# A change to a kernel

A Trainium2 kernel in raw Bass. Each change is traced through the code before it is run; then its result is given, and at the end why.

## The inputs

From the reference program:

~~~python
D_MODEL = 1024
BATCH = 1
SEQ = 512
DEPTH = 2
DEC_BATCH = 1
DEC_SEQ = 64
PAST_LEN = 256
CHUNK = 64
Q_BLOCK = 128
N_EVEN = (DEPTH + 1) // 2
N_ODD = DEPTH // 2
DEEP_ALPHA = (2.0 * DEPTH) ** 0.25
DEEP_BETA = (8.0 * DEPTH) ** -0.25
EPS = 1e-6
D_FF = 2816
GDN_H = 4
GDN_DK = 128
GDN_DV = 128
GDN_CONV = 4
GDN_QKV = GDN_H * (2 * GDN_DK + GDN_DV)
MLA_H = 4
MLA_NOPE = 128
MLA_ROPE = 64
MLA_V = 128
MLA_Q_LORA = 256
MLA_KV_LORA = 128
MLA_SCALE = (MLA_NOPE + MLA_ROPE) ** -0.5
ROPE_THETA = 10000.0
OFF_Z = GDN_QKV
OFF_B = OFF_Z + GDN_H * GDN_DV
OFF_A = OFF_B + GDN_H
OFF_QA = OFF_A + GDN_H
OFF_KVA = OFF_QA + MLA_Q_LORA
IN_COLS = OFF_KVA + MLA_KV_LORA + MLA_ROPE
MIX_OUT = GDN_H * GDN_DV + MLA_H * MLA_V
S5_M = 16
S5_G = D_MODEL // S5_M
S5_P = 64
kernel_name = 'hybrid_streaming_gdn_mla_s5'
~~~

The reference program's inputs, by name, type and shape:

~~~text
x_prompt: float32 [1, 512, 1024]
x_sample: float32 [1, 64, 1024]
c_prompt: float32 [1, 1024]
c_sample: float32 [1, 1024]
cache_mla_latent: float32 [1, 1, 256, 128]
cache_mla_krope: float32 [1, 1, 256, 64]
state_gdn: float32 [1, 1, 4, 128, 128]
state_gdn_conv: float32 [1, 1, 3, 1536]
state_s5_re: float32 [1, 1, 64, 64]
state_s5_im: float32 [1, 1, 64, 64]
w_ada: float32 [2, 1024, 9216]
b_ada: float32 [2, 9216]
ln_g: float32 [2, 3, 1024]
ln_b: float32 [2, 3, 1024]
w_ff_in: float32 [2, 2, 1024, 5632]
w_ff_out: float32 [2, 2, 2816, 1024]
w_mix_in: float32 [1, 1024, 2504]
gdn_conv_w: float32 [1, 4, 1536]
gdn_a_log: float32 [1, 4]
gdn_dt_bias: float32 [1, 4]
gdn_norm_w: float32 [1, 128]
mla_q_norm: float32 [1, 256]
mla_w_q_b: float32 [1, 256, 768]
mla_kv_norm: float32 [1, 128]
mla_w_kv_b: float32 [1, 128, 1024]
w_mix_out: float32 [1, 1024, 1024]
s5_lambda_re: float32 [1, 64, 64]
s5_lambda_im: float32 [1, 64, 64]
s5_log_dt: float32 [1, 64]
s5_b_re: float32 [1, 64, 64, 16]
s5_b_im: float32 [1, 64, 64, 16]
s5_c_re: float32 [1, 64, 16, 64]
s5_c_im: float32 [1, 64, 16, 64]
s5_d: float32 [1, 1024]
s5_w_glu: float32 [1, 1024, 1024]
s5_w_out: float32 [1, 1024, 1024]
~~~

## The kernel

This version passes the check below. Parts that the changes do not touch are left out, as marked.

~~~python
from contextlib import ExitStack
import numpy as np
import concourse.bass as bass
from concourse import mybir
F32 = mybir.dt.float32
F32R = mybir.dt.float32r
ALU = mybir.AluOpType
ACT = mybir.ActivationFunctionType
AX = mybir.AxisListType
P = 128
D = 1024
KD = D // P
# ... lines 13 to 64 left out
N_CONST = 7 + 1
# ... lines 66 to 71 left out
        self.eng, self.sem, self.n = eng, sem, 0
# ... lines 73 to 76 left out
def trunk(nc, i, o):
    stack = ExitStack()
    sem = lambda name: stack.enter_context(nc.semaphore(name))
# ... lines 80 to 86 left out
        def __init__(self, at, end):
            self.at, self.end = at, end
        def __call__(self, name, shape, dt=F32):
            words = 1
            for s in shape[1:]:
                words *= s
            t = nc.alloc_sbuf_tensor_at(name, shape, dt, offset=self.at)
            self.at += -(-words * 4 // 32) * 32
            assert self.at <= self.end, (name, self.at, self.end)
            return t
    x = Region(X0, U0)("x", [P, KD, TOKENS])
    ru = Region(U0, A0)
    u_hi, u_lo = (ru(n, [P, KD, TOKENS], F32R) for n in ("u_hi", "u_lo"))
    ra = Region(A0, W0)
    h_hi, h_lo = (ra(n, [P, HS, TOKENS], F32R) for n in ("h_hi", "h_lo"))
    rw = Region(W0, E0)
    w_raw = rw("w_raw", [P, NS, BLOCK])
    w_lo = nc.alloc_sbuf_tensor_at("w_lo", [P, NS, BLOCK], F32R, offset=W0)
    w_hi = rw("w_hi", [P, NS, BLOCK], F32R)
    re = Region(E0, TOP)
    ident = re("ident", [P, P])
    mean_w = re("mean_w", [P, P])
    masks = re("masks", [P, 7, P])
    swap = re("swap", [P, 3, P])
    onecol = re("onecol", [P, 32])
    mod = re("mod", [P, 3 * NMOD, KD, 2])
    c_col = re("c_col", [P, KD, 2])
    b_ada = re("b_ada_sb", [P, 3 * NMOD, KD])
    u_scale, u_shift, res_gate = (re(n, [P, NMOD, KD, 2]) for n in ("u_scale", "u_shift", "res_gate"))
    ln_g, ln_b = (re(n, [P, NMOD, KD]) for n in ("ln_g_sb", "ln_b_sb"))
    cols = re("cols", [P, NCOLS])
    sqrt_table = re("sqrt_table", [P, 1])
    E1 = re.at
    rt = Region(E1, TOP)
    sg, hf = (rt(n, [P, 2, TOKENS]) for n in ("sg", "hf"))
    c_act = rt("c_act", [P, 2, D])
    ada_w = rt("ada_w", [P, 2, 2, D])
    ada_out = rt("ada_out", [P, 2, D])
    uf = nc.alloc_sbuf_tensor_at("uf", [P, KD, TOKENS], F32, offset=A0)
    u_f32 = nc.alloc_sbuf_tensor_at("u_f32", [P, KD, TOKENS], F32, offset=U0 + KD * TOKENS * 4)
    def ln_scratch(n, at):
        hi = A0 + at * TOKENS * 4
        lo = hi + HS * TOKENS * 4
        return (nc.alloc_sbuf_tensor_at(f"sq{n}", [P, SQ, HALF], F32, offset=hi),
                nc.alloc_sbuf_tensor_at(f"ln_std{n}", [P, 2, HALF], F32, offset=lo),
                nc.alloc_sbuf_tensor_at(f"ln_rstd{n}", [P, 2, HALF], F32, offset=lo + TOKENS * 4))
    ln_tail = ln_scratch("_tail", SEGS[1][1])
    ln_front = (nc.alloc_sbuf_tensor_at("sq_front", [P, SQ, HALF], F32, offset=A0),
                nc.alloc_sbuf_tensor_at("ln_std_front", [P, 2, HALF], F32, offset=A0 + 2 * TOKENS * 4),
                nc.alloc_sbuf_tensor_at("ln_rstd_front", [P, 2, HALF], F32, offset=A0 + 3 * TOKENS * 4))
    def ln_tiles(n):
        return ln_front if n == 4 else ln_tail
    sum_tail = nc.alloc_sbuf_tensor_at("sum_tail", [P, TOKENS], F32, offset=A0 + SEGS[1][1] * TOKENS * 4)
    sum_front = nc.alloc_sbuf_tensor_at("sum_front", [P, TOKENS], F32, offset=A0)
    def tile_sum(n):
        return sum_front if n == 4 else sum_tail
    ada_w0 = nc.alloc_sbuf_tensor_at("ada_w0", [P, KD, KD, P], F32, offset=U0)
    ada_w1 = nc.alloc_sbuf_tensor_at("ada_w1", [P, KD, D], F32, offset=A0)
    ps = nc.alloc_psum_tensor("ps", [P, 8, 512], F32)
    def pair(n, width=HALF):
        return ps[:, 2 * n:2 * n + 2, 0:width]
    s_in = sem("conditioning_loaded")
    s_in2 = sem("conditioning_loaded_again")
    s_cst = sem("constants_loaded")
# ... lines 151 to 156 stand in the diff
    s_mod0 = sem("first_modulation_row_summed")
    s_mod1 = sem("second_modulation_row_summed")
    s_raw = [sem(f"weight_block_loaded_{n}") for n in range(NS)]
    s_whi = sem("weight_hi_ready")
    s_wlo = sem("weight_lo_ready")
    s_blk = sem("block_product_done")
    s_bh = sem("first_half_product_done")
    s_ra = sem("first_half_residual_ready")
    s_evac = sem("block_banks_free")
    s_sg = sem("silu_ready")
    s_hh = sem("hidden_hi_ready")
    s_hl = sem("hidden_ready")
    s_ts = sem("ln_tile_sum_ready")
    s_mean = sem("ln_mean_ready")
    s_cen = sem("ln_centred")
    s_sq = sem("ln_square_ready")
    s_var = sem("ln_square_summed")
    s_std = sem("ln_std_ready")
    s_ri = sem("ln_reciprocal_ready")
    s_rs = sem("ln_reciprocal_spread")
    s_nrm = sem("ln_normed")
    s_uf = sem("u_prompt_modulated")
    s_us = sem("u_sample_modulated")
    s_sv = sem("u_scales_ready")
    s_uhi = sem("u_hi_ready")
    s_up = sem("u_ready")
    s_x = sem("x_ready")
    s_dve = sem("vector_step")
    s_act = sem("scalar_step")
    s_out = sem("outputs_stored")
    first = {}
    n = 0
    for name, count in STREAM:
        first[name] = n
        n += count
    n_blocks = n
    done = lambda name: first[name] + dict(STREAM)[name]
    WIDTH = []
# ... lines 195 to 203 stand in the diff
    def split_hi(act, g):
        if g >= n_blocks:
            return
        act.wait_ge(s_raw[g % NS], 16 * (g // NS + 1))
        act.activation(w_hi[:, g % NS, 0:WIDTH[g]], w_raw[:, g % NS, 0:WIDTH[g]], ACT.Copy).then_inc(s_whi, 1)
    def split_lo(dve, g):
        if g >= n_blocks:
            return
        dve.wait_ge(s_raw[g % NS], 16 * (g // NS + 1))
        dve.wait_ge(s_whi, g + 1)
        dve.tensor_tensor(w_lo[:, g % NS, 0:WIDTH[g]], w_raw[:, g % NS, 0:WIDTH[g]],
                          w_hi[:, g % NS, 0:WIDTH[g]].bitcast(F32), ALU.subtract).then_inc(s_wlo, 1)
    def three(pe, out, wh, wl, mh, ml, start, stop):
        m = None
        for n_, (w, mv) in enumerate(((wh, mh), (wh, ml), (wl, mh))):
            for a in range(2):
                m = pe.matmul(out[:, a, :], w, mv[:, a, :], start=start and n_ == 0, stop=stop and n_ == 2)
        return m
    def three_half(pe, out, wh, wl, mh, ml, start, stop):
        m = None
        for n_, (w, mv) in enumerate(((wh, mh), (wh, ml), (wl, mh))):
            m = pe.matmul(out, w, mv, start=start and n_ == 0, stop=stop and n_ == 2)
        return m
    def weights(g, tiles, kk):
        return [w[:, g % NS, 0:kk * tiles * P].rearrange("p (k m c) -> p k m c", k=kk, m=tiles) for w in (w_hi, w_lo)]
    def keep_warm(pe, bank_, count):
        w = w_hi[:, first["mla"] % NS, :]
        for _ in range(count):
            pe.matmul(ps[:, bank_, :], w[:, 0:P], w[:, P:P + 512], start=True, stop=True)
    def tile_of(t):
        return t if callable(t) else (lambda k: t[:, k, :])
    def product(pe, name, b, tiles, kk, mov_hi, mov_lo, ready=None):
        g, hi, lo = first[name] + b, tile_of(mov_hi), tile_of(mov_lo)
        wh, wl = weights(g, tiles, kk)
        pe.wait_ge(s_wlo, g + 1)
        if g >= 2:
            pe.wait_ge(s_evac, g - 1)
        for m_ in range(tiles):
            for k in range(kk):
                if ready is not None and m_ == 0:
                    ready(k)
                mm = three(pe, pair(2 * (b % 2) + m_), wh[:, k, m_, :], wl[:, k, m_, :],
                           halves(hi(k)), halves(lo(k)), k == 0, k == kk - 1)
        mm.then_inc(s_blk, 1)
    def half_step(pe, g, b, tiles, kk, hi, lo, a, k):
        wh, wl = weights(g, tiles, kk)
        for m_ in range(tiles):
            mm = three_half(pe, pair(2 * (b % 2) + m_)[:, a, :], wh[:, k, m_, :], wl[:, k, m_, :],
                            halves(hi(k))[:, a, :], halves(lo(k))[:, a, :], k == 0, k == kk - 1)
        return mm
    def head(pe, name, n):
        g, hi, lo = first[name], tile_of(u_hi), tile_of(u_lo)
        pe.wait_ge(s_wlo, g + 1)
        if n:
            pe.wait_ge(s_ra, 2 * n)
        for k in range(KD):
            wait_u_half(pe, n, 0, k)
            half_step(pe, g, 0, 2, KD, hi, lo, 0, k)
            if n and k == 1:
                late_mean(pe, n - 1, 1)
        if n:
            square_sums(pe, n - 1, 1)
        pe.wait_ge(s_wlo, g + 2)
        for k in range(KD):
            if n and k == 3:
                rstd_spread(pe, n - 1, 1)
            half_step(pe, g + 1, 1, 2, KD, hi, lo, 0, k)
        for b in range(2):
            for k in range(KD):
                if b == 0:
                    wait_u_half(pe, n, 1, k)
                mm = half_step(pe, g + b, b, 2, KD, hi, lo, 1, k)
            mm.then_inc(s_blk, 1)
    def tail(pe, name, n, kk, mov_hi, mov_lo):
        g, hi, lo = first[name] + KD - 2, tile_of(mov_hi), tile_of(mov_lo)
        for b in range(2):
            pe.wait_ge(s_wlo, g + b + 1)
            pe.wait_ge(s_evac, g + b - 1)
            if b:
                mean_of_sum(pe, n, 1)
            for k in range(kk):
                mm = half_step(pe, g + b, b, 1, kk, hi, lo, 0, k)
            mm.then_inc(s_bh, 1)
        mean_of_sum(pe, n, 0)
        squares = {5: (0,), 6: (1,), 7: (2,), 8: (3, 4), 9: (5,), 10: (6, 7)}
        for b in range(2):
            for k in range(kk):
                step = b * kk + k
                if step == 2:
                    late_mean(pe, n, 0)
                for t in squares.get(step, ()):
                    square_sum(pe, n, 0, t)
                if step == 14:
                    rstd_spread(pe, n, 0)
                mm = half_step(pe, g + b, b, 1, kk, hi, lo, 1, k)
            mm.then_inc(s_blk, 1)
    def out_tensor(pe, name, n, kk, mov_hi, mov_lo, ready=None):
        for b in range(KD - 2):
            product(pe, name, b, 1, kk, mov_hi, mov_lo, ready if b == 0 else None)
        tail(pe, name, n, kk, mov_hi, mov_lo)
# ... lines 304 to 310 stand in the diff
        for s, (j0, n) in enumerate(SEGS):
            name = f"in{f}{s}"
            if s == 0:
                head(pe, name, n_ln)
            for b in range(0 if s else 2, n):
                product(pe, name, b, 2, KD, u_hi, u_lo)
            h0 = FT * f + j0
            hidden = lambda k: pe.wait_ge(s_hl, h0 + (n - 2 if k == 0 else n)) if k in (0, n - 2) else None
            if s == 0:
                for b in range(KD):
                    product(pe, f"out{f}{s}", b, 1, n, h_hi, h_lo, hidden if b == 0 else None)
            else:
                out_tensor(pe, f"out{f}{s}", n_ln, n, h_hi, h_lo, hidden)
    def ffn_scalar(act, f):
        for s, (j0, n) in enumerate(SEGS):
            g0 = first[f"in{f}{s}"]
            for b in range(n):
                split_hi(act, g0 + b + 2)
                act.wait_ge(s_blk, g0 + b + 1)
                act.activation(halves(sg[:, b % 2, :]), pair(2 * (b % 2)), ACT.Silu).then_inc(s_sg, 1)
            g1 = first[f"out{f}{s}"]
            stages = s5_parameter_stages_scalar(act)[f"out{f}{s}"] if f == 2 else {}
            for b in range(KD if s == 0 else KD - 2):
                split_hi(act, g1 + b + 2)
                if b in stages:
                    stages[b]()
        ln_scalar(act, f"out{f}1", (0, 2, 3, 5)[f])
    def ffn_vector(dve, f):
        site = (0, 2, 3, 5)[f]
        stages = s5_parameter_stages_vector(dve) if f == 2 else {}
        for s, (j0, n) in enumerate(SEGS):
            g0, h0 = first[f"in{f}{s}"], FT * f + j0
            for b in range(n):
                split_lo(dve, g0 + b + 2)
                dve.wait_ge(s_sg, h0 + b + 1)
                dve.tensor_tensor(halves(hf[:, b % 2, :]), pair(2 * (b % 2) + 1), halves(sg[:, b % 2, :]),
                                  ALU.mult).then_inc(s_evac, 1)
                dve.wait_ge(s_evac, g0 + b + 1)
                dve.tensor_copy(h_hi[:, b, :], hf[:, b % 2, :]).then_inc(s_hh, 1)
                dve.wait_ge(s_hh, h0 + b + 1)
                dve.tensor_tensor(h_lo[:, b, :], hf[:, b % 2, :], h_hi[:, b, :].bitcast(F32),
                                  ALU.subtract).then_inc(s_hl, 1)
                dve.wait_ge(s_hl, h0 + b + 1)
                if (f, s) in ADA_IN:
                    ada_unit(dve, ADA_IN[f, s], b // 2, b % 2)
                if (f, s) == (2, 1):
                    stages["in21"][b]()
            if s == 0:
                gate_vector(dve, site)
                for b in range(KD):
                    split_lo(dve, first[f"out{f}0"] + b + 2)
                    residual(dve, f"out{f}0", site, b)
                    if f == 0:
                        ada_unit(dve, SEGS[0][1], b // 2, b % 2)
                    if f == 2 and b in stages["out20"]:
                        stages["out20"][b]()
        out_vector(dve, f"out{f}1", site, stages.get("out21", {}))
    def residual_part(dve, site, b, lo, hi, st):
        a = lo // HALF
        return dve.scalar_tensor_tensor(out=x[:, b, lo:hi], in0=pair(2 * (b % 2))[:, a, lo - a * HALF:hi - a * HALF],
                                        scalar=res_gate[:, site, b, st:st + 1], in1=x[:, b, lo:hi], op0=ALU.mult,
                                        op1=ALU.add)
    def residual(dve, name, site, b):
        dve.wait_ge(s_blk, first[name] + b + 1)
# ... lines 375 to 472 left out
        if a:
            eng.wait_ge(s_us, KD * n + k + 1)
    nth = lambda n: n - (n > 4)
    def u_gpsimd(pool, n):
        for a in range(2):
            for k in range(KD):
                pool.wait_ge(s_uhi, ln_count(nth(n), a, k))
                pool.tensor_tensor(half(u_lo, k, a), half(u_f32, k, a), half(u_hi, k, a).bitcast(F32),
                                   ALU.subtract).then_inc(s_up, 1)
    def sum_gpsimd(pool, n):
        for b in range(1, KD - 2):
            pool.wait_ge(s_evac, first[LN_NAMES[n]] + b + 1)
            if b >= 2:
                pool.wait_ge(s_ts, SUM_STEPS * n + b - 1)
            pool.tensor_tensor(tile_sum(n)[:, :], x[:, 0, :] if b == 1 else tile_sum(n)[:, :], x[:, b, :],
                               ALU.add).then_inc(s_ts, 1)
        pool.wait_ge(s_ra, 2 * n + 1)
        pool.wait_ge(s_ts, SUM_STEPS * n + SUM_STEPS - 1)
        pool.tensor_tensor(tile_sum(n)[:, 0:HALF], tile_sum(n)[:, 0:HALF], half(x, KD - 2, 0),
                           ALU.add).then_inc(s_ts, 1)
    def wait_u_half(eng, n, a, k):
        eng.wait_ge(s_up, ln_count(nth(n), a, k))
    def wait_u(eng, n):
        wait_u_half(eng, n, 1, KD - 1)
    def ln_vector(dve, name, n):
        g_next = done(name)
        ln_std, ln_rstd = ln_tiles(n)[1:]
        if n < NMOD - 1:
            scale_vector(dve, n + 1)
        dve.wait_ge(s_bh, 2 * n + 1)
        residual_part(dve, n, KD - 2, 0, HALF, 0).then_inc(s_ra, 1)
        dve.wait_ge(s_bh, 2 * n + 2)
        residual_part(dve, n, KD - 1, 0, HALF, 0).then_inc(s_ra, 1)
        for a in range(2):
            dve.wait_ge(s_mean, 2 * n + a + 1)
            for k in range(KD):
                dve.tensor_tensor(half(x, k, a), half(x, k, a), pair(1)[:, a, :], ALU.subtract).then_inc(s_cen, 1)
            split_lo(dve, g_next + a)
            dve.wait_ge(s_std, 2 * n + a + 1)
            dve.reciprocal(ln_rstd[:, a, 0:QW], ln_std[:, a, 0:QW]).then_inc(s_ri, 1)
            dve.wait_ge(s_sq, ln_count(n, a, KD - 1))
            dve.wait_ge(s_cen, ln_count(n, a, KD - 1))
            dve.wait_ge(s_rs, 2 * n + a + 1)
            for k in range(KD):
                if a == 0 and k == KD - 2:
                    for b in range(KD - 2, KD):
                        dve.wait_ge(s_blk, first[name] + b + 1)
                        residual_second_half(dve, n, b)
                dve.tensor_tensor(half(x, k, a), half(x, k, a), spread_rstd(a), ALU.mult).then_inc(s_nrm, 1)
                if a and n < NMOD - 1 and k:
                    u_sample(dve, n + 1, k - 1)
        if n == NMOD - 1:
            return
        u_sample(dve, n + 1, KD - 1)
        wait_modulated(dve, n + 1)
        dve.wait_ge(s_nrm, ln_count(n, 1, KD - 1))
        for k in range(KD):
            dve.tensor_scalar(x[:, k, :], x[:, k, :], ln_g[:, n, k:k + 1], ln_b[:, n, k:k + 1],
                              ALU.mult, ALU.add).then_inc(s_x, 1)
        dve.wait_ge(s_x, KD * (n + 1))
    def ada_product(dve, w, t, st, n):
        flat = mod[:, :, :, :].rearrange("p c k b -> p (c k) b")
        ts = slice(t, t + 1) if isinstance(t, int) else bass.ds(t, 1)
        return dve.scalar_tensor_tensor(out=ada_out[:, n % 2, :], in0=w, scalar=1.0, in1=c_act[:, st, :],
# ... lines 537 to 552 stand in the diff
            for r in range(2):
                if not fresh:
                    pool.wait_ge(s_ada_t, 8 * v + 4 * r - 4)
                t = KD + 4 * v + 2 * r
                ts = slice(t, t + 2) if isinstance(v, int) else bass.ds(t, 2)
                pool.dma_start(ada_w[:, r, :, :], i["w_ada"][:, ts, :]).then_inc(s_ada_w[r], 16)
        if part == 0:
            body(u0 // 2, u0 == 0)
            return
        with pool.Fori(u0 // 2 + 1, u1 // 2) as v:
            body(v)
    def ada_unit(dve, u0, i_, r):
        dve.wait_ge(s_ada_w[r], 16 * (u0 // 2 + 1) + 16 * i_)
        for n in range(4):
            done_ = 4 * (u0 + r) + n - 1 + 8 * i_
            if not isinstance(i_, int) or done_ > 0:
                dve.wait_ge(s_ada_t, done_)
# ... lines 570 to 576 stand in the diff
            for k in range(KD):
                mm = pe.matmul(ps[:, 0, 2 * m_:2 * m_ + 2], ada_w0[:, m_, k, :], c_col[:, k, :],
                               start=k == 0, stop=k == KD - 1)
        mm.then_inc(s_mod0, 1)
    def with_bias(dve, c, src):
        bias = b_ada[:, c, :].rearrange("p (k b) -> p k b", b=1).broadcast_to([P, KD, 2])
        return dve.tensor_tensor(mod[:, c, :, :], src, bias, ALU.add)
    def ada_vector_first(dve):
        dve.wait_ge(s_ada_c, 1)
        for t in range(KD):
            if t % 2 == 0:
                dve.wait_ge(s_w1[t // 2], 16)
            for st in range(2):
                n = 2 * t + st
                if n >= 2:
                    dve.wait_ge(s_mod1, n - 1)
                ada_product(dve, ada_w1[:, t, :], KD + t, st, n).then_inc(s_mod1, 1)
        dve.wait_ge(s_mod1, 2 * KD)
        dve.wait_ge(s_cst, 16 * N_CONST)
        dve.wait_ge(s_mod0, 1)
        with_bias(dve, 0, ps[:, 0, 0:2 * KD].rearrange("p (k b) -> p k b", b=2))
    def gate_vector(dve, n):
        dve.wait_ge(s_ada_t, 2 * KD * (3 * n + 1))
        chains["dve"].step(with_bias(dve, 3 * n + 2, mod[:, 3 * n + 2, :, :]))
        w = 1.0 if n % 3 == 1 else 0.5
        chains["dve"].step(dve.tensor_scalar(res_gate[:, n, :, :], mod[:, 3 * n + 2, :, :], 1.0, w / ALPHA,
                                             ALU.add, ALU.mult))
    def scale_vector(dve, n):
        link = chains["dve"].step
        shift, scale = mod[:, 3 * n, :, :], mod[:, 3 * n + 1, :, :]
        if n:
            dve.wait_ge(s_ada_t, 2 * KD * 3 * n)
            with_bias(dve, 3 * n, shift)
        link(with_bias(dve, 3 * n + 1, scale))
        if n == 0:
            dve.tensor_scalar(u_scale[:, 0, :, :], scale, 1.0, None, ALU.add)
            link(dve.tensor_copy(u_shift[:, 0, :, :], shift))
            dve.nop().then_inc(s_sv, 1)
            return
        g = ln_g[:, n - 1, :].rearrange("p (k b) -> p k b", b=1).broadcast_to([P, KD, 2])
        b = ln_b[:, n - 1, :].rearrange("p (k b) -> p k b", b=1).broadcast_to([P, KD, 2])
        link(dve.tensor_scalar(scale, scale, 1.0, None, ALU.add))
        dve.tensor_tensor(u_scale[:, n, :, :], scale, g, ALU.mult)
        link(dve.tensor_tensor(u_shift[:, n, :, :], scale, b, ALU.mult))
        dve.tensor_tensor(u_shift[:, n, :, :], u_shift[:, n, :, :], shift, ALU.add).then_inc(s_sv, 1)
    ra = Region(A0, W0)
    xp = ra("xp", [P, QT, PADW])
    zg = ra("zg", [P, HEADS, TOKENS])
    qa = ra("qa", [P, 2, TOKENS])
    KV0 = ra.at
    kvraw = ra("kvraw", [P, TOKENS])
    misc = ra("misc", [P, TOKENS])
    ckv = ra("ckv", [P, KPAD])
    RM0 = ra.at
    rows_b = Region(RM0, W0)
    rm, rn = (rows_b(n, [P, TOKENS]) for n in ("rm", "rn"))
    rd = Region(A0, A0 + 20480)
    kd = rd("kd", [P, 5 * HEADS, P])
    uv = rd("uv", [P, 5 * HEADS, P])
    rr = Region(A0 + 20480, A0 + QT * PADW * 4)
    rows, t1, gcum = (rr(n, [P, TOKENS]) for n in ("rows", "t1", "gcum"))
    rt2 = Region(E1, TOP)
    qkv = rt2("qkv", [P, QT, TOKENS])
    ctmp = rt2("ctmp", [P, 2, PADW])
# ... lines 641 to 700 left out
    s_ct = sem("frame_columns_turned")
    s_col = sem("frame_columns_ready")
# ... lines 703 to 726 left out
    def mix_sync(sp):
        stream_load(sp, "mix_in", lambda b: i["w_mix_in"][b, :, :])
        stream_load(sp, "mla", lambda b: (i["w_q_b"], i["w_kv_b"])[b])
        stream_load(sp, "mix_out", lambda b: i["w_mix_out"][b, :, :])
# ... lines 731 to 782 left out
    def mix_in_scalar(act):
        def evacuate(src, t):
            act.activation(xp[:, t:t + 1, 3:3 + HALF], src[:, 0:1, :], ACT.Copy)
            act.activation(xp[:, t:t + 1, 3 + HALF:3 + SEQ], src[:, 1:2, 0:SEQ - HALF], ACT.Copy)
            return act.activation(xp[:, t:t + 1, SEQ + 6:PADW], src[:, 1:2, SEQ - HALF:HALF], ACT.Copy)
        def conv_silu(t):
            act.wait_ge(s_conv, 4 * t + 4)
            act.activation(qkv[:, t, 0:SEQ], ctmp[:, t % 2, 0:SEQ], ACT.Silu)
            act.activation(qkv[:, t, SEQ:TOKENS], ctmp[:, t % 2, SEQ + 3:SEQ + 3 + DEC],
                           ACT.Silu).then_inc(s_qkv, 1)
# ... lines 793 to 983 left out
    def norms_vector(dve):
        dve.wait_ge(s_ct, 1)
        dve.tensor_copy(ctok[:, 0:4, :], ps[:, 0, :].rearrange("p (b c) -> p b c", b=4))
        dve.tensor_copy(ctok[0:64, 4, :], ps[0:64, 1, 0:P]).then_inc(s_col, 1)
        dve.wait_ge(s_ru, 10)
        dve.wait_ge(s_col, 1)
# ... lines 990 to 996 left out
    def bank(n_, rows_=P, width=P):
# ... lines 998 to 1007 left out
    def gdn_tensor(pe):
# ... lines 1009 to 1077 left out
        pe.wait_ge(s_col, 1)
# ... lines 1079 to 1100 left out
    def gdn_scalar(act):
# ... lines 1102 to 1116 left out
        act.wait_ge(s_col, 1)
# ... lines 1118 to 1300 left out
    def scan_scalar(act):
        act.activation(zg[:, :, :], zg[:, :, :], ACT.Silu).then_inc(s_zs, 1)
# ... lines 1303 to 1393 left out
    def mla_tensor(pe):
# ... lines 1395 to 1425 left out
        for n_, (w, src) in enumerate(((swap[:, 0, :], qr[:, 0, :]), (swap[:, 0, :], qr[:, 1, :]),
                                       (swap[0:64, 1, :], misc[0:64, :]), (swap[0:64, 2, :], misc[0:64, :]))):
            for a in range(2):
                mm = pe.matmul(pair(n_)[:, a, :], w, halves(src)[:, a, :], start=True, stop=True)
# ... lines 1430 to 1467 left out
    def mla_scalar(act):
# ... lines 1469 to 1485 left out
        for n in range(NU + 3):
# ... lines 1487 to 1493 left out
            if 2 <= n < NU + 2:
                u = n - 2
                h, q0, nq, k0, nk = UNITS[u]
                act.wait_ge(s_tp, u + 1)
                if u >= 2:
                    act.wait_ge(s_pv, u - 1)
                full = nk // P
                src = ps[:, 2 + u % 2, :].rearrange("p (t c) -> p t c", c=P)
                ins = act.activation(ppt[:, u % 2, 0:full, 0:nq], src[:, 0:full, 0:nq], ACT.Copy)
                if nk % P:
                    ins = act.activation(ppt[0:nk % P, u % 2, full, 0:nq], src[0:nk % P, full, 0:nq], ACT.Copy)
                ins.then_inc(s_pc, 1)
            if n >= 3 and n % 4 == 2:
                h, q0, nq, k0, nk = UNITS[n - 3]
                gi = (n - 3) // 4
                act.wait_ge(s_pv, n - 2)
                act.activation(u_hi[:, 4:8, q0:q0 + nq],
                               ps[:, 4 + gi % 2, 0:HEADS * nq].rearrange("p (h t) -> p h t", h=HEADS),
                               ACT.Copy).then_inc(s_oh, 1)
    def mla_vector(dve):
        link = chains["dve"].step
        split_lo(dve, g_mla + 2)
        split_lo(dve, g_mla + 3)
        dve.wait_ge(s_rope, 32)
        for j in range(2):
            dve.wait_ge(s_rp, j + 1)
            link(dve.tensor_tensor(halves(rtmp[:, :]), pair(j), halves(rope[:, 1, :]), ALU.mult))
            link(dve.tensor_tensor(qr[:, j, :], qr[:, j, :], rope[:, 0, :], ALU.mult))
            dve.tensor_tensor(qr[:, j, :], qr[:, j, :], rtmp[:, :], ALU.add).then_inc(s_kr, 1)
            dve.wait_ge(s_kr, j + 1)
        dve.wait_ge(s_rp, 4)
        link(dve.tensor_tensor(halves(kr[:, 0:TOKENS]), pair(2), halves(rope[:, 0, :]), ALU.mult))
        link(dve.tensor_tensor(halves(rtmp[:, :]), pair(3), halves(rope[:, 1, :]), ALU.mult))
        dve.tensor_tensor(kr[:, 0:TOKENS], kr[:, 0:TOKENS], rtmp[:, :], ALU.add).then_inc(s_kr, 1)
        for n in range(NU + 3):
            if n < NU:
                h, q0, nq, k0, nk = UNITS[n]
                dve.wait_ge(s_sc, n + 1)
                if q0 < SEQ:
                    link(dve.memset(score(n, CH, nk - CH, nk), -1e30))
                link(dve.tensor_reduce(sm[0:nq, 0, n:n + 1], score(n, nq, 0, nk), AX.X, ALU.max))
                dve.tensor_scalar(sm[0:nq, 1, n:n + 1], sm[0:nq, 0, n:n + 1], -MLA_SCALE, None,
                                  ALU.mult).then_inc(s_mx, 1)
            if 1 <= n <= NU:
                u = n - 1
                h, q0, nq, k0, nk = UNITS[u]
                dve.wait_ge(s_sx, u + 1)
                link(dve.reciprocal(sm[0:nq, 3, u:u + 1], sm[0:nq, 2, u:u + 1]))
                dve.tensor_scalar(pp[0:nq, u % 3, 0:nk], pp[0:nq, u % 3, 0:nk], sm[0:nq, 3, u:u + 1], None,
                                  ALU.mult).then_inc(s_pn, 1)
            if n >= 3 and n % 4 == 2:
                h, q0, nq, k0, nk = UNITS[n - 3]
                gi = (n - 3) // 4
                dve.wait_ge(s_oh, 4 + gi + 1)
                dve.tensor_tensor(u_lo[:, 4:8, q0:q0 + nq],
                                  ps[:, 4 + gi % 2, 0:HEADS * nq].rearrange("p (h t) -> p h t", h=HEADS),
                                  u_hi[:, 4:8, q0:q0 + nq].bitcast(F32), ALU.subtract).then_inc(s_ol, 1)
    def mix_tensor(pe):
        mix_in_tensor(pe)
        gdn_tensor(pe)
        scan_tensor(pe)
        mla_tensor(pe)
        pe.wait_ge(s_ol, 9)
        out_tensor(pe, "mix_out", 1, KD, u_hi, u_lo)
    def out_scalar(act, name, n):
# ... lines 1559 to 1565 stand in the diff
        mix_in_scalar(act)
        gdn_scalar(act)
        scan_scalar(act)
        onorm_scalar(act)
        mla_scalar(act)
        out_scalar(act, "mix_out", 1)
    def mix_vector(dve):
        dve.wait_ge(s_ada_t, 4 * UNITS0)
        mix_in_vector(dve)
        gdn_vector(dve)
        scan_vector(dve)
        onorm_vector(dve)
        mla_vector(dve)
        gate_vector(dve, 1)
        out_vector(dve, "mix_out", 1)
        dve.wait_ge(s_out, 96)
    rp = Region(U0, A0)
    rot = rp("rot", [P, 2, PAIRS, NC])
    rho = rp("rho", [P, PAIRS, NC])
    bp = rp("bp", [P, 2, PAIRS, 32])
    S_SLOT = (first["glu"] + 2) % NS
    u3 = nc.alloc_sbuf_tensor_at("u3", [P, 2, 8, P], F32, offset=W0 + S_SLOT * BLOCK * 4)
    y3 = nc.alloc_sbuf_tensor_at("y3", [P, 2, SUB, P], F32, offset=W0 + (NS + S_SLOT) * BLOCK * 4)
    SQ0 = A0 + SEGS[1][1] * TOKENS * 4
    u2 = Region(A0 + KD * TOKENS * 4, SQ0)("u2", [P, 2, 8, NC])
    rq = Region(A0 + HS * TOKENS * 4, SQ0 + HS * TOKENS * 4)
    eb = rq("eb", [P, 2, 2, 4, P])
    tz = [rq(f"tz{n}", [P, 8, P]) for n in range(2)]
    ta, tb = (rq(n, [P, 4, NC]) for n in ("ta", "tb"))
    rl = Region(SQ0 + HS * TOKENS * 4, W0)
    bz, zz = (rl(n, [P, 2, 4, NC]) for n in ("bz", "zz"))
    rs = Region(E1, E1 + 4 * TOKENS * 4)
    be = rs("be", [P, 2, 2, 4, P])
    rz = Region(E1 + 4 * TOKENS * 4, TOP)
    par = rz("par", [P, 5, PAIRS])
    sc = rz("sc", [P, 9, PAIRS])
    ah = rz("ah", [P, 2, PAIRS])
    steps = rz("steps", [P, 17 + NC])
    d_skip = rz("d_skip", [P, KD])
    d_diag = rz("d_diag", [P, KD, 16])
    bb = rz("bb", [P, 2, PAIRS, 16])
    MAT = 2 * 4 * (SUB + 1) * 16 * 4
    WM1 = rz.at
    pw = rz("pw", [P, 2, PAIRS, SUB + 1])
    c_par = rz("c_par", [P, 2, PAIRS, 16])
    pa, pb = (rz(n, [P, 4 * 9 * 16]) for n in ("pa", "pb"))
    WM0 = rz.at
    wm_new = rz("wm_new", [P, 2, 4, SUB + 1, 16])
    WM2 = rz.at
    rz.at += MAT
    be_new = nc.alloc_sbuf_tensor_at("be_new", [P, 2, 4, P], F32, offset=WM2)
    wm = [nc.alloc_sbuf_tensor_at(f"wm{n}", [P, 2, 4, SUB + 1, 16], F32, offset=at) for n, at in enumerate((WM0, WM1, WM2))]
    xx = rz("xx", [P, 2, 2, 4, NC + 1])
    fin = rz("fin", [P, 2, 2, PAIRS])
    LAG0 = (SUB - 1) * 16
    hst = rz("hst", [P, LAG0 + P])
    b_par = nc.alloc_sbuf_tensor_at("b_par", [P, 2, PAIRS, 16], F32, offset=WM0)
    ang = nc.alloc_sbuf_tensor_at("ang", [P, PAIRS * (SUB + 1)], F32, offset=WM2)
    rnd = nc.alloc_sbuf_tensor_at("rnd", [P, PAIRS * (SUB + 1)], F32, offset=WM2 + 1152)
    lag_rows = nc.dram_tensor("lag_rows", [KD, P, LAG0 + P], F32, kind="Internal").ap()
    end_matrices = nc.dram_tensor("end_matrices", [KD, P, 2, 4, P], F32, kind="Internal").ap()
    output_matrices = nc.dram_tensor("output_matrices", [KD, P, 2, 4, SUB + 1, 16], F32, kind="Internal").ap()
    s_par = sem("s5_parameters_loaded")
# ... lines 1629 to 1661 left out
    def s5_sync(sp):
        glu = lambda b: i["w_glu"][b, :, :]
        g0 = first["glu"]
        for b in range(4):
            if b == 2:
                for n in range(KD):
                    frame_matrix_load(sp, n)
                sp.wait_ge(s_y5, KD)
            g = g0 + b
            sp.wait_ge(s_blk, g - NS + 1)
            sp.dma_start(w_raw[:, g % NS, 0:WIDTH[g]], glu(b)).then_inc(s_raw[g % NS], 16)
        stream_load(sp, "s5_out", lambda b: i["w_s5_out"][b, :, :])
# ... lines 1674 to 1677 left out
    def frame_matrix_load(sp, n):
        sp.wait_ge(s_hc, n + 1)
        sp.dma_start(lag_rows[n, :, :], hst[:, :]).then_inc(s_hs, 16)
        sp.wait_ge(s_hs, 16 * (n + 1))
        if n >= 2:
            sp.wait_ge(s_yo, n - 1)
        for j in range(SUB):
            sp.dma_start(tz[n % 2][16 * j:16 * j + 16, :, :],
# ... lines 1686 to 1701 left out
    def s5_gpsimd(pool):
        pool.wait_ge(s_ada_t, 4 * ADA_UNITS)
        for dst, src in ((par[:, :, :], i["s5_par"]), (steps[:, :], i["steps"]), (b_par[:, :, :, :], i["s5_b"]),
                         (c_par[:, :, :, :], i["s5_c"]), (d_skip[:, :], i["s5_d"])):
            pool.dma_start(dst, src).then_inc(s_par, 16)
# ... lines 1707 to 2048 left out
            if n >= 1:
                pe.wait_ge(s_y3, n)
            for g in range(8):
                m = pe.matmul(ps[0:NC, 4 + g % 2, (g // 2) * P:(g // 2) * P + P], u2[:, r, g, :], tz[r][:, g, :],
                              start=g < 2, stop=False)
            m.then_inc(s_yo, 1)
        def state_output(u):
            r = u % 2
            pe.wait_ge(s_x5, u + 1)
            for q in range(4):
                for z in range(2):
                    for h in range(2):
                        rows_ = slice(64 * h, 64 * h + 64)
                        m = pe.matmul(ps[0:NC, 4 + h, q * P:q * P + P], xx[rows_, r, z, q, 0:NC],
                                      wm[u % 3][rows_, z, q, 1:SUB + 1, :].rearrange("p j c -> p (j c)"),
                                      start=False, stop=q == 3 and z == 1)
            m.then_inc(s_t4, 1)
        def output_turn(u):
            pe.wait_ge(s_y3, u + 1)
            if u >= 1:
                pe.wait_ge(s_yg, u)
            for s in range(SUB):
                m = pe.transpose(ps[:, 6 + s // 4, (s % 4) * NC:(s % 4) * NC + NC], y3[0:NC, u % 2, s, :],
                                 ident[0:NC, 0:NC])
            m.then_inc(s_y5, 1)
        pe.wait_ge(s_evac, first["glu"])
        end_matrix_turn(0)
        frames_turn(0)
        pe.wait_ge(s_bp, 4)
        regroup(0)
        lags(0)
        frames_turn(1)
        for n in range(KD):
            end_inputs(n)
            if n >= 1:
                state_output(n - 1)
            if n + 1 < KD:
                regroup(n + 1)
                lags(n + 1)
                end_matrix_turn(n + 1)
            if n >= 1:
                output_turn(n - 1)
            frame_output(n)
            if n + 2 < KD:
                frames_turn(n + 2)
        state_output(KD - 1)
        output_turn(KD - 1)
        product(pe, "glu", 0, 2, KD, u_hi, u_lo, lambda k: pe.wait_ge(s_yl, k + 1))
        for b in range(1, 4):
            product(pe, "glu", b, 2, KD, u_hi, u_lo)
        out_tensor(pe, "s5_out", 4, KD, glu_hi, lambda k: h_lo[:, k, :], lambda k: pe.wait_ge(s_gl, k + 1))
    constant_loads = [(ident[:, :], i["ident"]), (mean_w[:, :], i["mean_w"]), (onecol[:, :], i["onecol"]),
                      (b_ada[:, :, :], i["b_ada"]), (ln_g[:, :, :], i["ln_g"]), (ln_b[:, :, :], i["ln_b"]),
                      (cols[:, :], i["cols"])]
    chains = {}
    block = stack.enter_context(nc.Block())
    @block.sync
    def _(sp):
        ada_sync(sp)
        ffn_sync(sp, 0)
        mix_sync(sp)
        ffn_sync(sp, 1)
        ffn_sync(sp, 2)
        s5_sync(sp)
# ... lines 2113 to 2119 stand in the diff
        u_gpsimd(pool, 0)
        ada_load(pool, 0, UNITS0, 1)
        sum_gpsimd(pool, 0)
        u_gpsimd(pool, 1)
        mix_gpsimd(pool)
        pool.wait_ge(s_ol, 9)
        pool.dma_start(c_act[:, :, :], i["c"]).then_inc(s_in2, 16)
        ada_load(pool, UNITS0, ADA_IN[2, 0], 0)
        sum_gpsimd(pool, 1)
        u_gpsimd(pool, 2)
        ada_load(pool, UNITS0, ADA_IN[2, 0], 1)
        ada_load(pool, ADA_IN[2, 0], ADA_UNITS, 0)
        sum_gpsimd(pool, 2)
        u_gpsimd(pool, 3)
        ada_load(pool, ADA_IN[2, 0], ADA_UNITS, 1)
        s5_gpsimd(pool)
        sum_gpsimd(pool, 4)
        u_gpsimd(pool, 5)
        sum_gpsimd(pool, 5)
        for a in range(2):
            for k in range(KD):
                pool.wait_ge(s_x, KD * (NMOD - 1) + KD * a + k + 1)
                pool.dma_start(half(o["y"], k, a), half(x, k, a)).then_inc(s_out, 16)
        pool.wait_ge(s_out, 16 * (2 * KD + STORES))
# ... lines 2144 to 2153 stand in the diff
            u_scalar(act, 0, a)
        ffn_scalar(act, 0)
        mix_scalar(act)
        ffn_scalar(act, 1)
        ffn_scalar(act, 2)
        s5_scalar(act)
        ffn_scalar(act, 3)
    @block.vector
    def _(dve):
        chains["dve"] = Chain(dve, s_dve)
        chains["s5"] = Chain(dve, s_s5v)
        ada_vector_first(dve)
        scale_vector(dve, 0)
        for b in range(2):
            split_lo(dve, b)
        for k in range(KD):
            u_sample(dve, 0, k)
        ffn_vector(dve, 0)
        mix_vector(dve)
        dve.wait_ge(s_ada_c, 2)
        ffn_vector(dve, 1)
        ffn_vector(dve, 2)
        s5_vector(dve)
        ffn_vector(dve, 3)
    @block.tensor
    def _(pe):
        ada_tensor_first(pe)
        ffn_tensor(pe, 0)
        mix_tensor(pe)
        ffn_tensor(pe, 1)
        ffn_tensor(pe, 2)
        late_mean(pe, 3, 1)
        square_sums(pe, 3, 1)
        rstd_spread(pe, 3, 1)
        s5_tensor(pe)
        ffn_tensor(pe, 3)
        late_mean(pe, 5, 1)
        square_sums(pe, 5, 1)
        rstd_spread(pe, 5, 1)
    stack.close()
def mixer_layout(a, n, tiles):
    w = n["w_mix_in"][0]
    z = lambda c: np.zeros((D, c), np.float32)
    w = np.concatenate([w[:, 0:1536], w[:, 2312:2440], w[:, 2440:2504], w[:, 2048:2052], z(28), w[:, 2052:2056], z(28),
                        w[:, 2056:2312], w[:, 1536:2048]], axis=1)
    a["w_mix_in"] = tiles(w, 2, KD)
    qb = n["mla_w_q_b"][0].reshape(256, HEADS, 192)
    qb = np.concatenate([qb[:, :, 0:128].reshape(256, 512), qb[:, :, 128:].reshape(256, 256)], axis=1)
    a["w_q_b"] = tiles(qb, 6, 2)[0]
    kb = n["mla_w_kv_b"][0].reshape(128, HEADS, 256)
    a["w_kv_b"] = np.ascontiguousarray(np.concatenate([kb[:, :, 0:128].reshape(128, 512),
                                                       kb[:, :, 128:].reshape(128, 512)], axis=1))
    a["w_mix_out"] = tiles(n["w_mix_out"][0], 1, KD)
    a["conv_state"] = np.ascontiguousarray(n["state_gdn_conv"][0, 0].reshape(3, QT, P).transpose(2, 1, 0))
    a["gdn_state"] = np.ascontiguousarray(n["state_gdn"][0, 0].transpose(1, 0, 2))
    a["cache_latent"] = np.ascontiguousarray(n["cache_mla_latent"][0, 0].T)
    kt = n["cache_mla_krope"][0, 0].T
    a["cache_rope"] = np.concatenate([kt, kt])
    for k, src, per in (("w_glu", "s5_w_glu", 2), ("w_s5_out", "s5_w_out", 1)):
        a[k] = tiles(n[src][0], per, KD)
    two = lambda v: v.reshape(PAIRS, P, *v.shape[2:]).swapaxes(0, 1)
    a["s5_par"] = np.stack([two(v) for v in (n["s5_lambda_re"][0], n["s5_lambda_im"][0],
                                             np.repeat(n["s5_log_dt"][0][:, None], 64, axis=1),
                                             n["state_s5_re"][0, 0], n["state_s5_im"][0, 0])], axis=1)
# ... lines 2218 to 2271 left out
def kernel(**inputs):
# ... lines 2273 to 2285 left out
    a["c_col"] = feat(np.stack([n["c_prompt"][0], n["c_sample"][0]], axis=1))
# ... lines 2287 to 2295 left out
    for s, (j0, m) in enumerate(SEGS):
        a[f"w_out{s}"] = np.ascontiguousarray(w[:, :, :, j0:j0 + m]).reshape(4, KD, P, m * P)
# ... lines 2298 to 2306 left out
~~~

## The check

Each version is built for the chip and then run in the instruction-level simulator with its race detector on. The run must end, and the outputs must be finite and agree with the reference within bounds. A version can fail by a data race, a semaphore race, a deadlock, NaN or inf, wrong values, a read of memory that it has not written, or a refusal by the build. The simulator fills memory that was never written with NaN and refuses most reads of bytes that still belong to an earlier tile. The race detector takes semaphore waits and drains, with what follows from them, as order. Queue order serves between TensorE's matmuls and transposes, except in the row-tile case below; on another engine it does not order a compute instruction's write after an earlier compute instruction's read, whatever the distance. It also counts as data races, when nothing orders them, two engines on one PSUM bank and 32-partition quadrant, reads included; two matmuls from different row tiles of one tiling mode into one bank and quadrant; and two Pool instructions in which different Q7 cores both read or both write the same 16 partitions, the cores being counted from each operand's start partition. A wait on an engine's compute instruction covers its earlier compute instructions. Most reads of SBUF or PSUM bytes last written under another tensor's name are refused, padding included.

## Change 1, to the kernel above

~~~diff
--- before.py
+++ after.py
@@ -151,6 +151,8 @@
     s_w0 = [sem(f"first_modulation_weights_{n}") for n in range(4)]
     s_w1 = [sem(f"second_modulation_weights_{n}") for n in range(4)]
     s_ada_w = [sem(f"modulation_weights_{n}") for n in range(2)]
+    s_col = sem("conditioning_column_loaded")
+    s_colc = sem("conditioning_column_ready")
     s_ada_c = sem("conditioning_ready")
     s_late = sem("late_constants_loaded")
     s_ada_t = sem("modulation_tile_summed")
@@ -195,9 +197,11 @@
     for name, count in STREAM:
         w_ = (SEGS[int(name[-1])][1] * P if name[:3] == "out" else KD * P if name in ("mix_out", "s5_out") else BLOCK)
         WIDTH += [1536, 1024] if name == "mla" else [w_] * count
-    def stream_load(sp, name, src):
+    def stream_load(sp, name, src, behind_first=None):
         for b in range(dict(STREAM)[name]):
             g = first[name] + b
+            if b == 1 and behind_first:
+                behind_first()
             if g >= NS:
                 sp.wait_ge(s_blk, g - NS + 1)
             sp.dma_start(w_raw[:, g % NS, 0:WIDTH[g]], src(b)).then_inc(s_raw[g % NS], 16)
@@ -304,7 +308,7 @@
     def ffn_sync(sp, f):
         for s, (j0, n) in enumerate(SEGS):
             win, wout = i["w_in"][f], i[f"w_out{s}"][f]
-            stream_load(sp, f"in{f}{s}", lambda b: win[j0 + b, :, :])
+            stream_load(sp, f"in{f}{s}", lambda b: win[j0 + b, :, :], (lambda: x_load(sp)) if (f, s) == (0, 0) else None)
             stream_load(sp, f"out{f}{s}", lambda b: wout[b, :, :])
     def ffn_tensor(pe, f):
         n_ln = (0, 2, 3, 5)[f]
@@ -537,16 +541,28 @@
                                         op0=ALU.mult, op1=ALU.mult,
                                         accum_out=flat[:, ts, st:st + 1].rearrange("p a b -> p (a b)"))
     def ada_sync(sp):
-        sp.dma_start(c_col[:, :, :], i["c_col"]).then_inc(s_in, 16)
-        sp.dma_start(c_act[:, :, :], i["c"]).then_inc(s_in, 16)
-        for j in range(4):
+        def shift_weights(j):
             sp.dma_start(ada_w0[:, 2 * j:2 * j + 2, :, :],
                          i["w_ada0"][:, 2 * j:2 * j + 2, :, :]).then_inc(s_w0[j], 16)
+        def scale_weights(j):
             sp.dma_start(ada_w1[:, 2 * j:2 * j + 2, :], i["w_ada"][:, 2 * j:2 * j + 2, :]).then_inc(s_w1[j], 16)
-    def conditioning_scalar(act, loaded, again):
-        act.wait_ge(loaded, 16 if again else 32)
-        if not again:
-            act.activation(c_col[:, :, :], c_col[:, :, :], ACT.Silu)
+        sp.dma_start(c_col[:, :, :], i["c_col"]).then_inc(s_col, 16)
+        shift_weights(0)
+        sp.dma_start(c_act[:, :, :], i["c"]).then_inc(s_in, 16)
+        scale_weights(0)
+        scale_weights(1)
+        shift_weights(1)
+        scale_weights(2)
+        shift_weights(2)
+        scale_weights(3)
+        shift_weights(3)
+    def x_load(sp):
+        sp.dma_start(x[:, :, :], i["x"]).then_inc(s_cst, 16)
+    def conditioning_column(act):
+        act.wait_ge(s_col, 16)
+        act.activation(c_col[:, :, :], c_col[:, :, :], ACT.Silu).then_inc(s_colc, 1)
+    def conditioning_scalar(act, loaded):
+        act.wait_ge(loaded, 16)
         act.activation(c_act[:, :, :], c_act[:, :, :], ACT.Silu).then_inc(s_ada_c, 1)
     def ada_load(pool, u0, u1, part):
         def body(v, fresh=False):
@@ -570,7 +586,7 @@
             ada_product(dve, ada_w[:, r, n // 2, :], 2 * KD + 2 * (u0 + r) + n // 2 + 4 * i_, n % 2,
                         n).then_inc(s_ada_t, 1)
     def ada_tensor_first(pe):
-        pe.wait_ge(s_ada_c, 1)
+        pe.wait_ge(s_colc, 1)
         for m_ in range(KD):
             if m_ % 2 == 0:
                 pe.wait_ge(s_w0[m_ // 2], 16)
@@ -1559,7 +1575,7 @@
         for b in range(KD - 2):
             split_hi(act, first[name] + b + 2)
             if n == 1 and b == 2:
-                conditioning_scalar(act, s_in2, True)
+                conditioning_scalar(act, s_in2)
         ln_scalar(act, name, n)
     def mix_scalar(act):
         act.wait_ge(s_ada_t, 4 * UNITS0)
@@ -2113,7 +2129,7 @@
         ffn_sync(sp, 3)
     @block.gpsimd
     def _(pool):
-        pool.wait_ge(s_mod1, 2 * KD - 2)
+        pool.wait_ge(s_cst, 16 * N_CONST)
         ada_load(pool, 0, UNITS0, 0)
         pool.dma_start(masks[:, :, :], i["masks"]).then_inc(s_late, 16)
         pool.dma_start(swap[:, :, :], i["swap"]).then_inc(s_late, 16)
@@ -2144,10 +2160,10 @@
     @block.scalar
     def _(act):
         chains["act"] = Chain(act, s_act)
-        act.dma_start(x[:, :, :], i["x"]).then_inc(s_cst, 16)
+        conditioning_column(act)
         for dst, src in constant_loads:
             act.dma_start(dst, src).then_inc(s_cst, 16)
-        conditioning_scalar(act, s_in, False)
+        conditioning_scalar(act, s_in)
         for b in range(2):
             split_hi(act, b)
         for a in range(2):
~~~

### Trace

1. The diff, hunk by hunk.
   - Semaphores: adds `s_col = sem("conditioning_column_loaded")` and `s_colc`.
   - `stream_load`: new argument `behind_first`, called at `b == 1`.
   - `ffn_sync`: passes `x_load` for `(f, s) == (0, 0)`.
   - `ada_sync`: `c_col` increments `s_col`, `c` increments `s_in`; the loads of `ada_w0` and `ada_w1` (`s_w0`, `s_w1`) are interleaved. Adds `x_load` (`s_cst`) and `conditioning_column` (`s_col`, `s_colc`); `conditioning_scalar` now waits for 16 always.
   - `ada_tensor_first`: waits on `s_colc`.
   - `out_scalar`: the call loses its flag.
   - Pool start: waits for `s_cst` at 16 * 8 in place of `s_mod1` at 14.
   - Scalar start: the x load leaves, `conditioning_column` enters.

2. The x load. `N_CONST = 7 + 1` gives a target of 128. ACT issues the seven entries of `constant_loads` for 112, and SP issues x for 16, which makes 128. `x_load` fires at `b == 1` of "in00", after the load of block 0. Could SP be held before it? Block 0 has g = 0, below NS, so the wait on `s_blk` is not reached, and the loads of `ada_sync` carry no waits at all. A waiter for all 128 cannot pass on a part, since the full total is required. The wait of DVE in `ada_vector_first` for `16 * N_CONST` stays in place, before the modulation is biased. This closes.

3. The modulation weights. `ada_tensor_first` waits for `s_w0[m_ // 2]` at 16 and `ada_vector_first` for `s_w1[t // 2]` at 16. Each index j from 0 to 3 is loaded exactly once: shift 0, 1, 2, 3 and scale 0, 1, 2, 3 all appear. Every load has its own semaphore, so the new issue order changes no meaning. The Trainium skill's DMA page says completion is not FIFO per issuing engine, and nothing here relies on that. This closes.

4. `s_in` and `s_in2`. Only `c_act` now increments `s_in`, by 16, and ACT waits for 16. The second use waits for `s_in2` at 16, which the pool's reload of `c_act` delivers. The count of `s_ada_c` goes to 1, then 2, as `dve.wait_ge(s_ada_c, 2)` asks. No wait loses its increment.

5. Pool start. `ada_load(pool, 0, UNITS0, 0)` with u0 = 0 calls `body(0, True)`, which skips the `s_ada_t` wait and fills `ada_w` for the first time. Does the removed wait on `s_mod1` protect something? `ada_vector_first` reads `ada_w1` at A0, while `ada_w` lies in the `rt` region after E1, so the old wait guarded no reuse of `ada_w`. The units processed by DVE still wait on `s_ada_w[r]`. No cycle: the constants depend only on ACT passing `conditioning_column`, whose wait depends on the first DMA of SP. This closes.

6. `c_col`. SP writes it, ACT applies Silu in place after `act.wait_ge(s_col, 16)` and increments `s_colc`, and PE waits for `s_colc` at 1 before `c_col[:, k, :]` is read. Taken alone, the chain is right.

7. The names. Is `s_col` free? Further down in `trunk`, at the same indentation, stands `s_col = sem("frame_columns_ready")`, directly after `s_ct = sem("frame_columns_turned")`. Both assignments bind the same local variable of `trunk`. `ada_sync` and `conditioning_column` are nested functions that look up `s_col` when they are called. They are called from the `@block.sync` and `@block.scalar` bodies, which stand after every semaphore definition. So both resolve to the second semaphore, "frame_columns_ready", and the first one is never used. `s_colc` has no second binding in the printed lines.

8. What the shared semaphore does early. The `c_col` DMA raises "frame_columns_ready" to 16, and ACT's `wait_ge(s_col, 16)` is met by that full count, since the frame increment lies in the mix phase, much later. The start of the kernel thus still works.

9. What it does in the mix. `norms_vector` waits for `s_ct`, then copies PSUM banks 0 and 1 into `ctok[:, 0:4, :]` and `ctok[0:64, 4, :]`, the second with `.then_inc(s_col, 1)`. The consumers are `dve.wait_ge(s_col, 1)`, `pe.wait_ge(s_col, 1)` in `gdn_tensor` and `act.wait_ge(s_col, 1)` in `gdn_scalar`. The value is already 16 when they come, and becomes 17 after the copy. All three waits pass at once and no longer carry the order from the copy. Nothing clears the semaphore in between in the printed lines.

10. Consequence on the engines. The reads that follow those waits are left out, but the semaphore is named for the frame columns, and in the mix only the copies into `ctok` signal it; the waits exist for those columns, or for the reuse of banks 0 and 1 that the copies read. PE may go past its wait while DVE is still copying, and ACT likewise. On DVE itself, the Trainium skill's VectorE page says a same-engine read after write is not made safe by the DRAIN, so a read of the columns there needs an order as well. Could another printed wait restore the order? `s_ru` at 10 precedes DVE's wait only; no printed wait of PE or ACT depends on the copy in another way.

11. Is it a semaphore race instead? The DMA's increments precede the DVE increment through ACT's wait, `s_colc` and the later chain, so the two incrementing parties are ordered. The wait for 1 is met by the DMA on every schedule. What is left unordered is the access to memory. A premature read of `ctok` could also meet bytes not yet written under that name, depending on the left-out layout and timing.

12. Weighing. The moved loads, counts and pool wait hold. The rebinding of `s_col` disables three waits on every schedule. The forecast is an unordered access around the `ctok` copy, reported as a data race; a refused read of unwritten bytes ranks second, and a semaphore race third.

Verdict before the run: it fails with a data race (chance of passing: 4 in 100).

### Result

The version failed with a data race.

~~~text
PsumBankConflict: PSUM bank conflict (core 0): DVE READ(ps) and the earlier PE WRITE(ps) both use PSUM bank 0, partitions 0-31, and nothing orders them: the earlier instruction is PE instruction #4320 and engine DVE is only synchronized with PE instructions through #4316.
Prior Instruction I-11662 :  PE Matmult out=[dt.float32@ps_set+384:[[4096, 128], [1, 128]]] in=[dt.float32@gcum_101_set:[[576, 4], [1, 128]], dt.float32@ident_57_set+3:[[128, 4], [0, 128]]] start_tensor_calc=True stop_tensor_calc=True tile_size=(32, 128) tile_position=(0, 0)  update:S[block_gram_ready_0]++1
Current Instruction I-4097 : DVE TensorCopy wait:S[frame_columns_turned]>=1 out=[dt.float32@ctok_112_set:[[640, 128], [1, 512]]] in=[dt.float32@ps_set:[[4096, 128], [1, 512]]] 
~~~

## Trying a fix

Step 7 found it; steps 9 and 10 give the effect. With `s_col` shared, PE passes the frame wait, and its #4320, I-11662, writes bank 0 before DVE's I-4097 has read it; `frame_columns_turned` covers PE only through #4316. The column load needs its own variable.

~~~diff
--- before.py
+++ after.py
@@ -152,5 +152,5 @@
     s_w1 = [sem(f"second_modulation_weights_{n}") for n in range(4)]
     s_ada_w = [sem(f"modulation_weights_{n}") for n in range(2)]
-    s_col = sem("conditioning_column_loaded")
+    s_cond_col = sem("conditioning_column_loaded")
     s_colc = sem("conditioning_column_ready")
     s_ada_c = sem("conditioning_ready")
@@ -547,5 +547,5 @@
         def scale_weights(j):
             sp.dma_start(ada_w1[:, 2 * j:2 * j + 2, :], i["w_ada"][:, 2 * j:2 * j + 2, :]).then_inc(s_w1[j], 16)
-        sp.dma_start(c_col[:, :, :], i["c_col"]).then_inc(s_col, 16)
+        sp.dma_start(c_col[:, :, :], i["c_col"]).then_inc(s_cond_col, 16)
         shift_weights(0)
         sp.dma_start(c_act[:, :, :], i["c"]).then_inc(s_in, 16)
@@ -560,5 +560,5 @@
         sp.dma_start(x[:, :, :], i["x"]).then_inc(s_cst, 16)
     def conditioning_column(act):
-        act.wait_ge(s_col, 16)
+        act.wait_ge(s_cond_col, 16)
         act.activation(c_col[:, :, :], c_col[:, :, :], ACT.Silu).then_inc(s_colc, 1)
     def conditioning_scalar(act, loaded):
~~~

The frame semaphore again counts only DVE's copy, so the three waits for 1 hold PE, ACT and DVE until it is done. The `c_col` load and ACT's wait for 16 meet on their own semaphore, which the failing version already allocated, so the semaphore total is unchanged. A clash of the new name or of `s_colc` in a left-out line, or a later fault hidden so far, remains possible but unlikely. Chance of passing: 92 in 100.

The patched version passed the check.

The run confirms that a separate semaphore variable removes the bank conflict in the simulator; the patched version was not run on a chip. The patch cures the fault: the frame waits again depend on DVE's copies, with no order beyond what was meant. It gives up no part of the change, whose loads, counts and pool wait stay. No other printed name is bound to two semaphores, so no other printed place needs mending.

## Why change 1 failed

The deciding rule is that two engines on one PSUM bank and quadrant need an order, reads included; it stands in the check and in the Trainium skill's PSUM page. Before the change, `pe.wait_ge(s_col, 1)` was met by the second copy in `norms_vector`, and a wait on an engine's compute instruction covers its earlier compute instructions, so the copy from bank 0 was done too.

A chip would be exposed too (not run): by that page an overlap raises `PSUM_COLLISION` and gives wrong reads, and a write landing first replaces columns not yet copied.

The trace in hindsight. Step 7 decided it, and steps 8 and 9 hold with the counts of 16, then 17. Step 10 rested on left-out lines: what follows `pe.wait_ge(s_col, 1)` is not printed. The line that issues I-11662 is among the left-out ones, so its place behind a frame wait is read from the message and from the passing run. It offered the `ctok` reads or the reuse of banks 0 and 1; the message settles PE's reuse of bank 0 as the first report. Step 12 put the weight on the `ctok` copy in general. Whether ACT's early pass or a read of unwritten `ctok` would also have been reported stays open. The patched version keeps the moved loads, counts and pool wait of steps 2 to 5, and passes with them in the simulator.

To carry over. When a change adds a semaphore variable to a long function whose nested functions are called at its end, search the whole function for another binding of that name, since the last one serves every use in those nested functions and an early increment can satisfy later waits.
